# A change to a kernel

A Trainium2 kernel in Tile. Each change is traced through the code before it is run; then its result is given, and at the end why.

## The inputs

From the reference program:

~~~python
D_MODEL = 1024
BATCH = 1
SEQ = 256
DEPTH = 2
D_MIX = D_MODEL
POOL_WIDTH = D_MIX // 4
POOL_WINDOWS = (2, 4, 8, 16)
POOL_GROUP_DIM = POOL_WIDTH // len(POOL_WINDOWS)
NSA_WIDTH = D_MIX - POOL_WIDTH
N_Q_HEADS = 8
HEAD_DIM = NSA_WIDTH // N_Q_HEADS
N_KV_GROUPS = 2
HEADS_PER_GROUP = N_Q_HEADS // N_KV_GROUPS
KV_WIDTH = N_KV_GROUPS * HEAD_DIM
N_BRANCHES = 3
CMP_STRIDE = 16
CMP_BLOCK = 2 * CMP_STRIDE
SLC_BLOCK = 64
N_SELECT = 16
WINDOW = 512
Q_BLOCK = 128
D_FF = 2816
D_IN = POOL_WIDTH + NSA_WIDTH + 6 * KV_WIDTH + N_BRANCHES * N_Q_HEADS
ALPHA = (2.0 * DEPTH) ** 0.25
BETA = (8.0 * DEPTH) ** -0.25
LN_EPS = 1e-5
NEG_BIG = -1e30
SEL_BIG = 1e30
GRID_W = 64
CTX_LEN = 256
HEAD_DIM_2 = 64
A_Q_HEADS = 8
A_KV_HEADS = 2
B_HEADS = 4
B_KEY_DIM = 128
B_VAL_DIM = 128
HGRN_CHUNK = 32
C_HEADS = 16
NA_ROWS = 8
NA_COLS = 16
CONV_W = 3
ROPE_THETA = 10000.0
EPS = 1e-6
ATTN_SCALE = HEAD_DIM_2 ** -0.5
HGRN_SCALE = B_KEY_DIM ** -0.5
N_EVEN = (DEPTH + 1) // 2
def setup_inputs(seed=0):
    out = dict(first_inputs(seed))
    for name, value in second_inputs(seed + 1).items():
        if name != "x":
            out[name + "_2"] = value
    return out
def setup_inputs(seed=0):
    import zlib
    import numpy as np
    out = dict(_drawn_inputs(seed))
    spreads = {}
    factors = {'pool_scale': 8.0,
     'cmp_pos_k': 57.01,
     'cmp_pos_v': 8.0,
     'even_q_norm_2': 6.966,
     'even_k_norm_2': 8.0,
     'odd_rpb_2': 8.0,
     'ffn_conv_b_2': 4.206}
    for name, (base, spread) in spreads.items():
        noise = np.random.default_rng([zlib.crc32(name.encode()), seed]).standard_normal(out[name].shape)
        drawn = base * np.exp(spread * noise) if base else spread * noise
        out[name] = jnp.asarray(drawn.astype(out[name].dtype))
    for name, factor in factors.items():
        out[name] = (out[name] * factor).astype(out[name].dtype)
    return out
~~~

## The kernel

This version passes the check below. Parts that the changes do not touch are left out, as marked.

~~~python
import math
from contextlib import ExitStack
import numpy as np
import concourse.bass as bass
from concourse import mybir
F32 = mybir.dt.float32
F32R = mybir.dt.float32r
I32 = mybir.dt.int32
U8 = mybir.dt.uint8
AF = mybir.ActivationFunctionType
OP = mybir.AluOpType
AX = mybir.AxisListType
D = 1024
S = 256
FF = 2816
NF = FF // 128
JOBS = ((1, 2, 1, 1), (1, 2, 1, 4))
HSTEP = 2
UORDER = (0, 1, 2, 3, 4, 5, 10, 11, 12, 6, 7, 8, 9)
ALPHA = 4.0 ** 0.25
NEG = -1e30
RS_S = 13.340035430855922
RS_Q = ((-4.2429540123997, 5.2677255700648296), (-0.9036901085629149, 1.707548576012267))
class Kern:
    def __init__(self, tc, aps):
        self.tc, self.nc, self.a = tc, tc.nc, aps
        self.n = 0
        self.fence, self.nsplit = None, 0
    def uid(self, s):
        self.n += 1
        return f"{s}_{self.n}"
    def pool(self, name, bufs=1, psum=False, **kw):
        if psum:
            kw = dict(space=bass.MemoryType.PSUM)
        return self.tc.tile_pool(name=self.uid(name), bufs=bufs, reuse_waits="tile", **kw)
    def t(self, pool, shape, tag, dt=F32, bufs=None):
        kw = {} if bufs is None else dict(bufs=bufs)
        return pool.tile(list(shape), dt, tag=tag, name=self.uid(tag), **kw)
    def acc(self):
        return self.t(self.psum, [128, 512], "acc", bufs=4)
    def mm(self):
        return self.t(self.psum, [128, 512], "mm", bufs=self.nmm)
    def xb(self):
        return self.t(self.psum, [128, 512], "xb", bufs=4 - self.nmm)
    def act(self, out, in_, func=AF.Copy, **kw):
        return self.nc.scalar.activation(out, in_, func, **kw)
    def tt(self, out, a, b, op):
        return self.nc.vector.tensor_tensor(out, a, b, op=op)
    def ts(self, out, a, s1, s2, op0, op1=None):
        if op1 is None:
            self.nc.vector.tensor_scalar(out, a, s1, None, op0=op0)
        else:
            self.nc.vector.tensor_scalar(out, a, s1, s2, op0=op0, op1=op1)
    def stt(self, out, a, s, b, op0, op1, **kw):
        return self.nc.vector.scalar_tensor_tensor(out, a, s, b, op0=op0, op1=op1, **kw)
    def mmul(self, out, l, r, start, stop):
        self.nc.tensor.matmul(out, l, r, start=start, stop=stop)
    def tr(self, out, in_):
        p = in_.shape[0]
        self.nc.tensor.transpose(out, in_, self.ident[:p, :p])
    def rsqrt(self, x, n, scale, eps, pool=False):
        sm = self.small
        v, y, a, p, q = (self.t(sm, [128, n], f"rs{c}{n}") for c in "vyapq")
# ... lines 64 to 84 left out
        return y
    def split(self, src, n):
        raw = self.t(self.wp, [128, 1024], "wraw", bufs=4)
        self.nc.sync.dma_start(raw[:, :n], src)
        hi = self.t(self.wp, [128, 1024], "whi", F32R, bufs=self.wbufs)
        lo = self.t(self.wp, [128, 1024], "wlo", F32R, bufs=self.wbufs)
        with ExitStack() as es:
            if self.fence and self.nsplit > 0:
                for i in self.fence:
                    es.enter_context(self.after(i))
                if self.nsplit == 3:
                    self.fence = None
            self.nsplit += 1
            self.act(hi[:, :n], raw[:, :n])
            self.tt(lo[:, :n], raw[:, :n], hi[:, :n].bitcast(F32), OP.subtract)
        return hi, lo
    def after(self, i):
        return self.tc.issue_after(i.ins)
    def set_fence(self, ins):
        self.fence, self.nsplit = ins, 0
    def form_a(self, out, hi, lo, xh, xl, m, c0, c1):
        K = 8
        for k in range(K):
            wh, wl = hi[:, k * m:(k + 1) * m], lo[:, k * m:(k + 1) * m]
            self.mmul(out, wh, xh[:, k, c0:c1], k == 0, False)
            self.mmul(out, wh, xl[:, k, c0:c1], False, False)
            self.mmul(out, wl, xh[:, k, c0:c1], False, k == K - 1)
    def form_b(self, out, xh, xl, wh, wl, start, stop):
        self.mmul(out, xh, wh, start, False)
        self.mmul(out, xl, wh, False, False)
        self.mmul(out, xh, wl, False, stop)
    def hilo(self, hi, lo, src):
        return self.act(hi, src), self.tt(lo, src, hi.bitcast(F32), OP.subtract)
    def setup(self, cst):
# ... lines 119 to 123 left out
        def cut(*shape):
            nonlocal o
            n = int(np.prod(shape))
            v = c[:, o:o + n]
            o += n
            if len(shape) == 2:
                v = v.rearrange("p (a b) -> p a b", a=shape[0])
            return v
# ... lines 132 to 146 left out
    def setup_late(self):
        nc, a = self.nc, self.a
        self.late()
        nc.sync.dma_start(self.cols, a["cols"])
        with self.pool("hm") as hp:
            hm = self.t(hp, [128, 7, 128], "hm")
            nc.sync.dma_start(hm, a["hmask"])
            nc.vector.tensor_copy(self.hmask, hm)
    def col(self, name, i=0, n=1, p=128):
        o = self.coff[name] + i
        return self.cols[:p, o:o + n]
    def bcast_row(self, tile, name, off, n):
        src = self.a[name][off:off + n].partition_broadcast(128)
        self.nc.sync.dma_start(tile, src)
    def to_xt(self, src, xh, xl, t, scale=None, bias=None):
        for kk in range(2):
            ps = self.mm().rearrange("p (k t) -> p k t", k=4)
            for k in range(4):
                j = kk * 4 + k
                if isinstance(src, list):
                    w = src[0].shape[1]
                    self.tr(ps[:, k, :], src[j * 128 // w][:, j * 128 % w:j * 128 % w + 128])
                else:
                    self.tr(ps[:, k, :], src[:, j * 128:(j + 1) * 128])
            ts_ = slice(t * 128, (t + 1) * 128)
            if scale is None:
                last = self.hilo(xh[:, kk * 4:kk * 4 + 4, ts_], xl[:, kk * 4:kk * 4 + 4, ts_], ps)
            else:
                for k in range(0, 4, 2):
                    j = kk * 4 + k
                    xf = self.t(self.tmp, [128, 2, 128], "xf", bufs=4)
                    self.ts(xf[:, 0, :], ps[:, k, :], scale[:, j:j + 1], bias[:, j:j + 1], OP.mult, OP.add)
                    self.act(xf[:, 1, :], ps[:, k + 1, :], AF.Identity, scale=scale[:, j + 1:j + 2],
                             bias=bias[:, j + 1:j + 2])
                    last = self.hilo(xh[:, j:j + 2, ts_], xl[:, j:j + 2, ts_], xf)
        return last
    def ln(self, ys, c, xa, xh, xl, vec, alpha):
        nc = self.nc
        for t in range(2):
# ... lines 186 to 195 left out
            for i in range(4):
                x = xa[:, t, i * 256:(i + 1) * 256]
                if i % 2 == 0:
                    self.ts(x, x, mv[:, 0:1], rs, OP.subtract, OP.mult)
                else:
                    self.act(x, x, AF.Identity, scale=rs, bias=nb)
        if xh is not None:
            for t in range(2):
                last = self.to_xt(xa[:, t, :], xh, xl, t, self.col("ln_g", vec * 8, 8), self.col("ln_b", vec * 8, 8))
            self.set_fence(last)
            self.lnlast = last[1]
        for j in self.jobs:
            self.ctx_unit(j)
        def resid():
            gb, bb = (self.t(self.tmp, [128, 1024], "xn", bufs=2) for _ in range(2))
            self.bcast_row(gb, "ln_rows", vec * 2048, 1024)
            self.bcast_row(bb, "ln_rows", vec * 2048 + 1024, 1024)
            for t in range(2):
                self.stt(xa[:, t, :], xa[:, t, :], alpha, gb, OP.mult, OP.mult)
                self.stt(xa[:, t, :], bb, alpha, xa[:, t, :], OP.mult, OP.add)
        return resid
    def xt_tiles(self, pool, n):
        return (self.t(pool, [128, 8, n], "xh", F32R), self.t(pool, [128, 8, n], "xl", F32R))
    def down(self, src, nk, hfun, jobs=0):
        ys = [[self.acc() for _ in range(2)] for _ in range(2)]
        TAIL = self.wbufs - 1
        tail = []
        def go(k, w, h, t, ns=(0, 1)):
            for n in ns:
                sl = slice(n * 512, (n + 1) * 512)
                ts_ = slice(t * 128, (t + 1) * 128)
                self.form_b(ys[t][n], h[0][:, ts_], h[1][:, ts_], w[0][:, sl], w[1][:, sl], k == 0, k == nk - 1)
        for j in range(nk // 2):
            raw = src[j]
            for i in range(2):
                k = 2 * j + i
                w = self.split(raw[:, i * 1024:(i + 1) * 1024], 1024)
                h = hfun(k)
                if nk == NF and self.side is not None and k < nk - 4:
                    with self.after(h[2]):
                        next(self.side, None)
                if k < nk - TAIL:
                    go(k, w, h, 0)
                    go(k, w, h, 1)
                else:
                    tail.append((k, w, h))
        for t in range(2):
            for n in range(2):
                for k, w, h in tail:
                    go(k, w, h, t, (n,))
        self.jobs = [self.ctx_prep() for _ in range(jobs)]
        return ys
    def hsplit(self, h, n, bufs=5):
        hi = self.t(self.fp, [128, n], "hhi", F32R, bufs=bufs)
        lo = self.t(self.fp, [128, n], "hlo", F32R, bufs=bufs)
        return hi, lo, self.hilo(hi, lo, h)[1]
# ... lines 252 to 274 left out
        for which, src in ((0, kc), (1, vc)):
# ... lines 276 to 316 left out
    def hybrid(self, l, xh, xl, yh, yl, resid):
        nc, a = self.nc, self.a
        with self.pool("mix") as mp, ExitStack() as es:
# ... lines 320 to 330 left out
            gt = self.t(mp, [128, 2, 24], "gt")
            def proj(j, dst, scale=1.0, ps=None):
                raw = a["hyb_a"][l, j]
                ps = self.mm() if ps is None else ps()
                for i in range(2):
                    hi, lo = self.split(raw[:, i * 768:(i + 1) * 768], 768)
                    self.form_a(ps[:96, i * 256:(i + 1) * 256], hi, lo, xh, xl, 96, 0, 256)
                    if j > 1:
                        next(cmp, None)
                    if i == 0:
                        yield
                self.act(dst[:96], ps[:96].rearrange("p (a b) -> p a b", a=2), scale=scale)
                yield
            def run(*gs):
                for g in gs:
                    for _ in g:
                        pass
            def qproj(g, **kw):
                for j in range(2):
                    yield from proj(4 + g * 2 + j, qs[g][:, 2 * j:2 * j + 2, :], 96 ** -0.5, **kw)
# ... lines 351 to 384 left out
    def nsa(self, g, q, ks, kw, vt, kcmp, vblk, gv, yh, yl, mp, fill, jobs):
# ... lines 386 to 405 left out
        for t in range(2):
            L = 128 * (t + 1)
# ... lines 408 to 459 left out
        raw = self.a["hyb_u"][l]
        ps = self.mm()
# ... lines 462 to 482 left out
        for p0, tl, src in ((0, 0, s2[:, 0]), (64, 0, s4[:, 0]), (0, 1, s8), (64, 1, s16)):
            self.tt(w[p0:p0 + 64, tl, :], src[p0:p0 + 64, 16:], self.icnt[p0:p0 + 64, tl, :], OP.mult)
        self.tt(w, w, u[:, :, 16:], OP.subtract)
        ps = self.acc()
        yp = self.t(mp, [128, 2, 256], "yp")
# ... lines 488 to 498 left out
            def resid():
                self.setup_late()
                self.ts(xa, xa, ALPHA, None, OP.mult)
# ... lines 502 to 533 left out
        def load(l, n):
            if l < 2 and (l, n) not in raws:
                raws[l, n] = self.t(mp, [128, 1024], "mraw", bufs=2)
                nc.sync.dma_start(raws[l, n], a["w_mod"][l, n])
# ... lines 538 to 562 left out
    def mod_finish(self, cst):
        mc = self.modc
        for l in range(2):
            for s in range(2):
                nn = 16 if (l == 1 and s == 1) else 48
                o = 16 if (l == 0 and s == 1) else 0
                self.tt(mc[:, l, s, o:nn], mc[:, l, s, o:nn], self.col("b_mod", l * 48 + o, nn - o), OP.add)
        for l in range(2):
            for s in range(2):
                for j in range(2):
                    if (l, s, j) in ((1, 1, 1), (0, 1, 0)):
                        continue
                    self.stt(self.pre[:, l, s, j, :], mc[:, l, s, 8 + 24 * j:16 + 24 * j], 1.0,
                             self.col("norm_pre", (l * 2 + j) * 8, 8), OP.add, OP.mult)
        self.gw = self.t(cst, [128, 2, 2, 2, 8], "gwc")
        for l in range(2):
            for s in range(2 - l):
                for j in range(2):
                    self.tt(self.gw[:, l, s, j, :], mc[:, l, s, 16 + 24 * j:24 + 24 * j],
                            self.col("norm_post", (l * 2 + j) * 8, 8), OP.mult)
    def grow(self, pool, l, s, j):
        g = self.t(pool, [128, 1024], f"grow{s}")
        for kk in range(2):
            ps = self.mm()
            for k in range(4):
                c = self.gw[:, l, s, j, kk * 4 + k:kk * 4 + k + 1]
                self.nc.tensor.transpose(ps[:, k * 128:(k + 1) * 128], c.to_broadcast([128, 128]), self.ident)
            self.act(g[:, kk * 512:(kk + 1) * 512], ps)
        return g
    def pre_norm(self, x, xn, t, l, s, j, xh, xl):
        v = self.t(self.small, [128, 1], "pnv")
        self.act(xn, x, AF.Square, accum_out=v)
        r = self.rsqrt(v, 1, 1.0 / 1024, 1e-6)
        self.act(xn[:, :512], x[:, :512], scale=r)
        self.ts(xn[:, 512:], x[:, 512:], r, None, OP.mult)
        return self.to_xt(xn, xh, xl, t, self.pre[:, l, s, j, :], self.modc[:, l, s, 24 * j:24 * j + 8])
    def pre_norms(self, X, ts, l, j, xh, xl):
        for t in ts:
            xn = self.t(self.tmp, [128, 1024], "xn", bufs=2)
            self.set_fence(self.pre_norm(X[:, t, :], xn, t, l, 0 if t < 2 else 1, j, xh, xl))
    def post_half(self, n, y, g, tmp, v):
        sl = slice(n * 512, (n + 1) * 512)
        self.act(tmp[:, sl], y, AF.Square, accum_out=v[:, n:n + 1])
        self.tt(tmp[:, sl], y, g[:, sl], OP.mult)
    def post_norm(self, X, t, tmp, v):
        w = self.t(self.small, [128, 1], "qnw")
        self.tt(w, v[:, 0:1], v[:, 1:2], OP.add)
        r = self.rsqrt(w, 1, 1.0 / 1024, 1e-6)
        self.stt(X[:, t, :], tmp, r, X[:, t, :], OP.mult, OP.add)
    def post2(self, X, ys, g, yp):
        for t in range(2):
            tmp = self.t(self.tmp, [128, 1024], "xn", bufs=2)
            v = self.t(self.small, [128, 2], "qnv")
            for n in range(2):
                self.post_half(n, ys[t][n], g, tmp, v)
            self.post_norm(X, t, tmp, v)
    def down4(self, X, src, nk, hfun, gs, yp, ntail):
        yt = self.t(yp, [128, 4, 1024], "y4")
        v = self.t(yp, [128, 4, 2], "v4")
        def go(k, w, h, t, ys):
            ts_ = slice(t * 128, (t + 1) * 128)
            self.form_b(ys[t], h[0][:, ts_], h[1][:, ts_], w[0], w[1], k == 0, k == nk - 1)
        for n in range(2):
            ys = [self.acc() for _ in range(4)]
            tail = []
            k = 0
            while k < nk:
                c = min(4, nk - k)
                raw = src[n][:, k * 512:(k + c) * 512]
                for i in range(0, c, 2):
                    w = self.split(raw[:, i * 512:(i + 2) * 512], 1024)
                    for q in range(2):
                        kk = k + i + q
                        h = hfun(kk)
                        wq = [x[:, q * 512:(q + 1) * 512] for x in w]
                        if n == 1 and kk >= nk - ntail:
                            tail.append((kk, wq, h))
                        else:
                            for t in range(4):
                                go(kk, wq, h, t, ys)
                k += c
            for t in range(4):
                for kk, wq, h in tail:
                    go(kk, wq, h, t, ys)
                self.post_half(n, ys[t], gs[t // 2], yt[:, t, :], v[:, t, :])
                if n == 1:
                    self.post_norm(X, t, yt[:, t, :], v[:, t, :])
    def conv_up(self, l, nt, xh, xl, h, fp):
        ns = nt // 256
        a = self.a
        cw = lambda tap, i: self.col("conv_w", (l * 3 + tap) * 44 + i)
        for f in range(NF):
            raw = a["ffn_up"][l, f]
            us = []
            for j in range(2):
                hi, lo = self.split(raw[:, j * 1024:(j + 1) * 1024], 1024)
                ps = self.mm()
                self.form_a(ps[:, :nt], hi, lo, xh, xl, 128, 0, nt)
                i = j * 22 + f
                u = self.t(fp, [128, nt], f"cu{j}", bufs=2)
                self.act(u, ps[:, :nt], AF.Identity, scale=cw(1, i), bias=self.col("conv_b", l * 44 + i))
                uv = u.rearrange("p (s t) -> p s t", s=ns)
                pv = ps[:, :nt].rearrange("p (s t) -> p s t", s=ns)
                self.stt(uv[:, :, 1:], pv[:, :, :255], cw(0, i), uv[:, :, 1:], OP.mult, OP.add)
                self.stt(uv[:, :, :255], pv[:, :, 1:], cw(2, i), uv[:, :, :255], OP.mult, OP.add)
                us.append(u)
            th = self.t(fp, [128, nt], "cth", bufs=2)
            self.act(th, us[1], AF.Tanh, scale=0.5)
            self.stt(th, th, 1.0, us[1], OP.add, OP.mult)
            self.stt(h[:, f, :], th, 0.5, us[0], OP.mult, OP.mult)
    def unit_w(self, u):
        return [self.split(self.a["even_u"][u][:, i * 1024:(i + 1) * 1024], 1024) for i in range(2)]
    def unit(self, u, xh, xl, dst, ws=None):
        ws = self.unit_w(u) if ws is None else ws
        ps = self.xb()
        for i in range(2):
            hi, lo = ws[i]
            if u < 6:
                self.form_a(ps[:, i * 256:(i + 1) * 256], hi, lo, xh, xl, 128, 0, 256)
                continue
            for kk in range(4):
                k = i * 4 + kk
                w = slice(kk * 256, (kk + 1) * 256)
                for t in range(2):
                    ts_ = slice(t * 128, (t + 1) * 128)
                    self.form_b(ps[:, t * 256:(t + 1) * 256], xh[:, k, ts_], xl[:, k, ts_], hi[:, w], lo[:, w],
                                k == 0 and t == 0, k == 7 and t == 1)
        pv = ps.rearrange("p (a b) -> p a b", a=2)
        if u >= 6:
            self.act(dst, pv)
        elif u >= 2:
            self.act(dst, pv, AF.Tanh, scale=0.5)
            self.ts(dst, dst, 0.5, 0.5, OP.mult, OP.add)
        else:
            th = self.t(self.tmp, [128, 2, 256], "uth")
            self.act(th, pv, AF.Tanh, scale=0.5)
            self.stt(dst, th, 1.0, pv, OP.add, OP.mult)
    def unit_dst(self, u, q, F, pb, pa, T):
        tt, ts_ = slice(2 * T, 2 * T + 2), slice(T * 256, (T + 1) * 256)
        if u < 6:
            d, j = divmod(u, 2)
            hs = slice(2 * j, 2 * j + 2)
            return q[:, hs, ts_] if d == 0 else F[:, d - 1, T, hs, :]
        if u < 10:
            return pb[:, tt, (u - 6) * 256:(u - 5) * 256]
        return pa[:, tt, (u - 10) * 256:(u - 9) * 256]
    def ctx_prep(self):
        u = self.nunit
        self.nunit += 1
        return u, self.unit_w(u)
    def ctx_unit(self, job=None):
        u, ws = self.ctx_prep() if job is None else job
        d = self.t(self.cxp, [128, 2, 256], "ud")
        self.unit(u, *self.cx, d, ws)
        self.nc.sync.dma_start(self.spill[u], d)
    def even(self, X):
        nc, a = self.nc, self.a
        with self.pool("ep") as eb:
            pb = self.t(eb, [128, 4, 1024], "ptokb")
            pa = self.t(eb, [128, 4, 768], "ptoka")
            self.even_mix(X, pa, pb)
            with self.pool("po") as yp:
                xh, xl = self.xt_tiles(yp, 512)
                for t in (2, 3, 0, 1):
                    self.to_xt([pa[:, t, :512], pb[:, t, 512:]], xh, xl, t)
                gs = [self.grow(yp, 0, s, 0) for s in range(2)]
                self.down4(X, a["even_o"], 8, lambda k: (xh[:, k, :], xl[:, k, :]), gs, yp, 6)
    def even_mix(self, X, pa, pb):
        nc, a = self.nc, self.a
        with self.pool("ev") as ep, self.pool("hg") as hp, ExitStack() as es:
            q = self.t(ep, [128, 4, 512], "hq")
            F = self.t(ep, [128, 2, 2, 4, 256], "hf")
            with self.pool("xt") as xp:
                xh, xl = self.xt_tiles(xp, 256)
                self.pre_norms(X, range(2), 0, 0, xh, xl)
                while self.nunit < 13:
                    self.ctx_unit()
                for u in range(13):
                    nc.sync.dma_start(self.unit_dst(u, q, F, pb, pa, 1), self.spill[u])
                self.cxs.close()
                ap = es.enter_context(self.pool("ap", side="right"))
                hg = self.hgrn(X, q, F, pb, hp)
                at = self.attn_tiles(ap)
                pc = self.attn_prep(pa, (2, 3), *at, ap)
                pl = self.attn_prep(pa, (0, 1), *at, ap)
                for u in UORDER:
                    self.unit(u, xh, xl, self.unit_dst(u, q, F, pb, pa, 0))
                    for _ in range(HSTEP):
                        next(hg, None)
                    next(pc, None)
                    if u in UORDER[-4:]:
                        next(pl, None)
            for _ in pc:
                pass
            with self.pool("aa") as ap:
                hs = self.attn_heads(pa, pl, *at[1:], ap)
                for _ in hs:
                    next(hg, None)
                for _ in hg:
                    pass
        nc.sync.dma_start(X[:, 2:4, :], a["ctx"])
    def proj_b(self, src, w, nn, dst, xh, xl):
        for n in range(nn):
            ps = [self.acc() for _ in range(4)]
            for j in range(2):
                raw = src[n][:, j * 4 * w:(j + 1) * 4 * w]
                for i in range(2):
                    hi, lo = self.split(raw[:, i * 2 * w:(i + 1) * 2 * w], 2 * w)
                    for kk in range(2):
                        kx = j * 4 + i * 2 + kk
                        for t in range(4):
                            ts_ = slice(t * 128, (t + 1) * 128)
                            self.form_b(ps[t][:, :w], xh[:, kx, ts_], xl[:, kx, ts_], hi[:, kk * w:(kk + 1) * w],
                                        lo[:, kk * w:(kk + 1) * w], kx == 0, kx == 7)
            for t in range(4):
                self.act(dst[:, t, n * w:(n + 1) * w], ps[t][:, :w])
    def attn_tiles(self, ep):
        wr = self.t(ep, [128, 640], "qkw")
        self.bcast_row(wr, "qk_norm", 0, 640)
        return wr, self.t(ep, [128, 4, 512], "qT"), self.t(ep, [128, 512], "kT")
    def attn_prep(self, pt, ts, wr, qT, kT, ep):
        nc = self.nc
        e = nc.gpsimd
        kps = self.acc()
        for i, t in enumerate(ts):
            jk = self.t(ep, [128, 640], "rope")
# ... lines 789 to 818 left out
        nc.vector.tensor_copy(kT[:, ts[0] * 128:(ts[1] + 1) * 128], kps[:, :256])
    def attn_heads(self, pt, prep, qT, kT, ep):
        nc = self.nc
        for t in (2, 3, 0, 1):
# ... lines 823 to 839 left out
    def softmax_pv(self, ep, sp, nk, l, o, vfun):
        m = self.t(ep, [128, 1], "am", bufs=6)
        self.nc.vector.tensor_reduce(m, sp, axis=AX.X, op=OP.max, negate=True)
        P = self.t(ep, [128, 512], "aP", bufs=3)
        self.act(P[:, :nk * 128], sp, AF.Exp, bias=m, accum_out=l)
        self.pv(ep, P, nk, o, vfun)
    def pv(self, ep, P, nk, o, vfun):
        pp = self.acc()
        for kk in range(nk):
            self.tr(pp[:, kk * 128:(kk + 1) * 128], P[:, kk * 128:(kk + 1) * 128])
        pT = self.t(ep, [128, 512], "apT", bufs=3)
        self.act(pT[:, :nk * 128], pp[:, :nk * 128])
        for kk in range(nk):
            self.mmul(o, pT[:, kk * 128:(kk + 1) * 128], vfun(kk), kk == 0, kk == nk - 1)
    def hgrn(self, X, q, F, pb, ep):
# ... lines 855 to 860 left out
        kk = X[:, 2:4, :].rearrange("p d (h t) -> p d h t", h=4)
        PR = (slice(0, 2), slice(2, 4))
        def pick(v, off, *dims):
            return bass.AP(v.tensor, v.offset + off, [v.ap[0]] + [list(x) for x in dims])
        for st in (1, 0):
            T0 = st * 256
            sl = slice(T0, T0 + 256)
            A = self.t(ep, [128, 4, 2, 256], "hA")
# ... lines 869 to 871 left out
            def diag_view(ap, j, p):
                return ap[:, PR[p], j * 384:j * 384 + 128]
# ... lines 874 to 946 left out
            for j in range(2):
                t = st * 2 + j
                o = self.mm()
                for h in range(4):
                    oh = o[:, h * 128:(h + 1) * 128]
                    for sj in range(2):
                        self.mmul(oh, A[:, h, sj, j * 128:(j + 1) * 128],
                                  pb[:, st * 2 + sj, h * 128:(h + 1) * 128], sj == 0, st == 1 and sj == 1)
                    if st == 0:
                        for d in range(2):
# ... lines 957 to 961 left out
                r = self.rsqrt(v, 4, 1.0 / 128, 1e-6)
                bg = pb[:, t, 512:]
                y = self.t(ep, [128, 512], "hy")
                yv = y.rearrange("p (h d) -> p h d", h=4)
                self.tt(yv, o.rearrange("p (h d) -> p h d", h=4), r[:, :, None].to_broadcast([128, 4, 128]), OP.mult)
                self.stt(yv, yv, 0.5, ow[:, None, :].to_broadcast([128, 4, 128]), OP.mult, OP.mult)
                jk = self.t(ep, [128, 512], "hkT", bufs=2)
                self.act(jk, bg, AF.Tanh, scale=0.5)
                self.stt(jk, jk, 1.0, bg, OP.add, OP.mult)
                self.tt(bg, y, jk, OP.mult)
                yield
    def odd(self, X, ytok):
        nc, a = self.nc, self.a
        with self.pool("od") as ep:
            xh, xl = self.xt_tiles(ep, 512)
            self.pre_norms(X, range(4), 1, 0, xh, xl)
            vt = self.t(ep, [128, 4, 1024], "ovt")
            self.proj_b(a["odd_v"], 512, 2, vt, xh, xl)
            for hg in range(2):
                os = lss = None
                for j in range(hg * 4, hg * 4 + 4):
                    kT = self.t(ep, [128, 512], "okT", bufs=3)
                    qT = self.t(ep, [128, 256], "oqT", bufs=3)
                    raw = a["odd_a"][j]
                    for i in range(2):
                        hi, lo = self.split(raw[:, i * 1024:(i + 1) * 1024], 1024)
                        ps = self.xb()
                        n = 512 if i == 0 else 256
                        self.form_a(ps[:, :n], hi, lo, xh, xl, 128, 0, n)
                        if i == 0:
                            self.act(kT, ps)
                        else:
                            self.act(qT, ps[:, :256], scale=0.125)
                    if os is None:
                        os = [self.acc(), self.acc()]
                        lss = [self.t(ep, [128, 8], "ols", bufs=4) for _ in range(2)]
                    bt = self.t(ep, [128, 2, 2, 256], "rpb", bufs=2)
                    nc.sync.dma_start(bt.rearrange("p a b c -> p (a b c)"), a["rpb"][j])
                    for hh in range(2):
                        h = 2 * j + hh
                        p0 = hh * 64
                        hq = h % 8
                        for t in range(2):
                            sp = self.mm()
                            self.mmul(sp, qT[p0:p0 + 64, t * 128:(t + 1) * 128], kT[p0:p0 + 64, :], True, True)
                            P = self.t(ep, [128, 512], "oP", bufs=4)
                            m = self.t(ep, [128, 2], "om", bufs=6)
                            nc.vector.tensor_tensor_reduce(P[:, :256], sp[:, :256], bt[:, hh, t, :], -1.0, -NEG,
                                                           op0=OP.add, op1=OP.min, accum_out=m[:, 0:1])
                            nc.vector.tensor_reduce(m[:, 1:2], sp[:, 256:], axis=AX.X, op=OP.max, negate=True)
                            self.tt(m[:, 0:1], m[:, 0:1], m[:, 1:2], OP.min)
                            l2 = self.t(ep, [128, 2], "ol2", bufs=6)
                            self.act(P[:, :256], P[:, :256], AF.Exp, scale=-1.0, bias=m[:, 0:1], accum_out=l2[:, 0:1])
                            self.act(P[:, 256:], sp[:, 256:], AF.Exp, bias=m[:, 0:1], accum_out=l2[:, 1:2])
                            self.tt(lss[t][:, hq:hq + 1], l2[:, 0:1], l2[:, 1:2], OP.add)
                            self.pv(ep, P, 4, os[t][:, hq * 64:(hq + 1) * 64],
                                    lambda kk: vt[:, kk, h * 64:(h + 1) * 64])
                for t in range(2):
                    nc.vector.reciprocal(lss[t], lss[t])
                    self.tt(ytok[:, t, hg * 512:(hg + 1) * 512].rearrange("p (h d) -> p h d", d=64),
                            os[t].rearrange("p (h d) -> p h d", d=64),
                            lss[t][:, :, None].to_broadcast([128, 8, 64]), OP.mult)
    def ffn2(self, X, l, nt):
        a = self.a
        with self.pool("fh") as fp:
            self.fp = fp
            h = self.t(fp, [128, NF, nt], "h")
            with self.pool("fx") as xp:
                xh, xl = self.xt_tiles(xp, nt)
                self.pre_norms(X, range(nt // 128), l, 1, xh, xl)
                self.conv_up(l, nt, xh, xl, h, xp)
            with self.pool("fo") as yp:
                self.fp = yp
                gs = [self.grow(yp, l, s, 1) for s in range(nt // 256)]
                if nt == 512:
                    self.down4(X, a["ffn_d0"], NF, lambda k: self.hsplit(h[:, k, :], nt, 8), gs, yp, 6)
                else:
                    ys = self.down(a["ffn_d1"], NF, lambda k: self.hsplit(h[:, k, :], nt, 5))
                    self.post2(X, ys, gs[0], yp)
    def odd_layer(self, X):
        nc, a = self.nc, self.a
        with self.pool("oy") as yp:
            ytok = self.t(yp, [128, 2, 1024], "ytok")
            self.odd(X, ytok)
            with self.pool("ox") as xp:
                xh, xl = self.xt_tiles(xp, 256)
                for t in range(2):
                    self.to_xt(ytok[:, t, :], xh, xl, t)
                g = self.grow(xp, 1, 0, 0)
                ys = self.down(a["odd_o"], 8, lambda k: (xh[:, k, :], xl[:, k, :]))
                self.post2(X, ys, g, xp)
    def build(self):
        nc, a = self.nc, self.a
        with self.pool("cst") as cst, self.pool("small", bufs=4) as small, self.pool("tmp") as tmp:
            self.small, self.tmp = small, tmp
            X = self.t(cst, [128, 4, 1024], "X")
# ... lines 1058 to 1060 left out
            with self.pool("w") as wp:
                self.wp, self.wbufs, self.nunit = wp, 4, 0
                with self.pool("ps1", psum=True) as psum:
                    self.psum, self.nmm = psum, 2
                    with ExitStack() as self.cxs:
                        self.cxp = self.cxs.enter_context(self.pool("cx", side="right"))
                        sp = self.cxs.enter_context(self.tc.tile_pool(name="sp", bufs=1, space=bass.MemoryType.DRAM))
                        self.spill = sp.tile([13, 128, 2, 256], F32, tag="spill", name="spill")
                        with self.pool("mod") as mp:
                            self.side = self.mod_steps(X, cst, mp)
                            self.block1(X)
                            for _ in self.side:
                                pass
                            self.side = None
                            self.mod_finish(cst)
                        self.even(X)
                with self.pool("ps3", psum=True) as psum:
                    self.psum, self.nmm = psum, 4
                    self.ffn2(X, 0, 512)
                with self.pool("ps4", psum=True) as psum:
                    self.psum, self.nmm = psum, 2
                    self.odd_layer(X)
                with self.pool("ps5", psum=True) as psum:
                    self.psum, self.nmm = psum, 4
                    self.ffn2(X, 1, 256)
                for t in range(2):
                    nc.sync.dma_start(a["out"][:, t, :], X[:, t, :])
COLS = [("ln_g", 48), ("ln_b", 48), ("pool_scale", 4), ("cmp_pos", 128), ("b_mod", 96),
        ("norm_pre", 32), ("norm_post", 32), ("conv_w", 264), ("conv_b", 88)]
def _consts():
    f = np.float32
# ... lines 1092 to 1113 left out
def _lay(i):
    c = np.ascontiguousarray
    def fa(w, m):
        k, n = w.shape
        return w.reshape(k // 128, 128, n // m, m).transpose(2, 1, 0, 3)
    def colv(v):
        v = v.reshape(-1, v.shape[-1] // 128, 128)
        return v.transpose(2, 0, 1).reshape(128, -1)
    def kout(w):
        return w.reshape(-1, 2, 128, 1024).transpose(0, 2, 1, 3).reshape(-1, 128, 2048)
    def pair(g, u):
        return np.stack([fa(g, 128), fa(u, 128)], axis=2).reshape(-1, 128, 2048)
    L = range(2)
# ... lines 1127 to 1160 left out
    parts = [colv(ln[:, 0]), colv(ln[:, 1]), colv(i["pool_scale"]), pos.reshape(128, -1), colv(i["b_mod_2"]),
             colv(npre), colv(npost), colv(i["ffn_conv_w_2"]), colv(i["ffn_conv_b_2"])]
# ... lines 1163 to 1175 left out
    o["qk_norm"] = c(np.concatenate([np.tile(i["even_q_norm_2"][0], 8), np.tile(i["even_k_norm_2"][0], 2)]))
    o["out_norm"] = c(i["hgrn_out_norm_2"][0])
    wq = i["odd_w_qkv_2"][0]
# ... lines 1179 to 1195 left out
def kernel(**inputs):
    import concourse.bacc as _bacc
    import concourse.tile as _tile
    from concourse.bass_utils import run_bass_kernel_spmd as _run
    arrays = _lay({k: np.asarray(v) for k, v in inputs.items()})
    nc = _bacc.Bacc("TRN2", target_bir_lowering=False, num_devices=1)
    aps = {k: nc.dram_tensor(k, v.shape, mybir.dt.from_np(v.dtype), kind="ExternalInput").ap() for k, v in arrays.items()}
    aps["out"] = nc.dram_tensor("out", (128, 2, 1024), F32, kind="ExternalOutput").ap()
    with _tile.TileContext(nc) as tc:
        Kern(tc, aps).build()
    r = _run(nc, [arrays], core_ids=[0])
    return np.ascontiguousarray(r.results[0]["out"].transpose(1, 0, 2)).reshape(1, S, D)
~~~

## The check

Each version is built for the chip and then run in the instruction-level simulator with its race detector on. The run must end, and the outputs must be finite and agree with the reference within bounds. A version can fail by a data race, a semaphore race, a deadlock, NaN or inf, wrong values, a read of memory that it has not written, or a refusal by the build. The simulator fills memory that was never written with NaN and refuses most reads of bytes that still belong to an earlier tile. Tile gives a tile its slot at its first write; tiles of one tag take their slots in the order in which the code first writes them, while other ready work may be reordered; a deadlock over slots is found when the kernel is built. The race detector takes semaphore waits and drains, with what follows from them, as order. Queue order serves between TensorE's matmuls and transposes, except in the row-tile case below; on another engine it does not order a compute instruction's write after an earlier compute instruction's read, whatever the distance. It also counts as data races, when nothing orders them, two engines on one PSUM bank and 32-partition quadrant, reads included; two matmuls from different row tiles of one tiling mode into one bank and quadrant; and two Pool instructions in which different Q7 cores both read or both write the same 16 partitions, the cores being counted from each operand's start partition. A wait on an engine's compute instruction covers its earlier compute instructions. Most reads of SBUF or PSUM bytes last written under another tensor's name are refused, padding included.

## Change 1, to the kernel above

~~~diff
--- before.py
+++ after.py
@@ -14,7 +14,7 @@
 S = 256
 FF = 2816
 NF = FF // 128
-JOBS = ((1, 2, 1, 1), (1, 2, 1, 4))
+JOBS = ((1, 1, 1, 1), (1, 1, 1, 6))
 HSTEP = 2
 UORDER = (0, 1, 2, 3, 4, 5, 10, 11, 12, 6, 7, 8, 9)
 ALPHA = 4.0 ** 0.25
@@ -158,9 +158,9 @@
     def bcast_row(self, tile, name, off, n):
         src = self.a[name][off:off + n].partition_broadcast(128)
         self.nc.sync.dma_start(tile, src)
-    def to_xt(self, src, xh, xl, t, scale=None, bias=None):
+    def to_xt(self, src, xh, xl, t, scale=None, bias=None, psum=None):
         for kk in range(2):
-            ps = self.mm().rearrange("p (k t) -> p k t", k=4)
+            ps = (psum or self.mm)().rearrange("p (k t) -> p k t", k=4)
             for k in range(4):
                 j = kk * 4 + k
                 if isinstance(src, list):
@@ -599,7 +599,7 @@
     def pre_norms(self, X, ts, l, j, xh, xl):
         for t in ts:
             xn = self.t(self.tmp, [128, 1024], "xn", bufs=2)
-            self.set_fence(self.pre_norm(X[:, t, :], xn, t, l, 0 if t < 2 else 1, j, xh, xl))
+            self.set_fence(self.pre_norm(X[:, t, :], xn, t % 2, l, t // 2, j, xh, xl))
     def post_half(self, n, y, g, tmp, v):
         sl = slice(n * 512, (n + 1) * 512)
         self.act(tmp[:, sl], y, AF.Square, accum_out=v[:, n:n + 1])
@@ -616,60 +616,61 @@
             for n in range(2):
                 self.post_half(n, ys[t][n], g, tmp, v)
             self.post_norm(X, t, tmp, v)
-    def down4(self, X, src, nk, hfun, gs, yp, ntail):
+    def down4(self, X, src, nk, prep, pick, gs, yp, ntail, banks, done):
         yt = self.t(yp, [128, 4, 1024], "y4")
         v = self.t(yp, [128, 4, 2], "v4")
+        order = (2, 3, 0, 1)
         def go(k, w, h, t, ys):
-            ts_ = slice(t * 128, (t + 1) * 128)
-            self.form_b(ys[t], h[0][:, ts_], h[1][:, ts_], w[0], w[1], k == 0, k == nk - 1)
+            self.form_b(ys[t], *pick(h, t), w[0], w[1], k == 0, k == nk - 1)
         for n in range(2):
-            ys = [self.acc() for _ in range(4)]
+            ys = {t: banks(n, t)() for t in order}
             tail = []
-            k = 0
-            while k < nk:
-                c = min(4, nk - k)
-                raw = src[n][:, k * 512:(k + c) * 512]
-                for i in range(0, c, 2):
-                    w = self.split(raw[:, i * 512:(i + 2) * 512], 1024)
-                    for q in range(2):
-                        kk = k + i + q
-                        h = hfun(kk)
-                        wq = [x[:, q * 512:(q + 1) * 512] for x in w]
-                        if n == 1 and kk >= nk - ntail:
-                            tail.append((kk, wq, h))
-                        else:
-                            for t in range(4):
-                                go(kk, wq, h, t, ys)
-                k += c
-            for t in range(4):
+            for k in range(0, nk, 2):
+                w = self.split(src[n][:, k * 512:(k + 2) * 512], 1024)
+                for q in range(2):
+                    h = prep(k + q)
+                    wq = [x[:, q * 512:(q + 1) * 512] for x in w]
+                    if k >= nk - ntail[n]:
+                        tail.append((k + q, wq, h))
+                    else:
+                        for t in order:
+                            go(k + q, wq, h, t, ys)
+            for t in order:
                 for kk, wq, h in tail:
                     go(kk, wq, h, t, ys)
                 self.post_half(n, ys[t], gs[t // 2], yt[:, t, :], v[:, t, :])
                 if n == 1:
                     self.post_norm(X, t, yt[:, t, :], v[:, t, :])
-    def conv_up(self, l, nt, xh, xl, h, fp):
+                    done(t)
+    def conv_up(self, l, nt, parts, h, fp):
+        a = self.a
+        for f0, nf in [(0, 2)] + [(f, 1) for f in range(2, NF)]:
+            ws = [self.split(a["ffn_up"][l, f0 + i // 2][:, i % 2 * 1024:(i % 2 + 1) * 1024], 1024)
+                  for i in range(2 * nf)]
+            ps = [self.mm() for _ in ws]
+            for xh, xl, c in parts:
+                for w, p in zip(ws, ps):
+                    self.form_a(p[:, c:c + 256], *w, xh, xl, 128, 0, 256)
+            for i in range(nf):
+                self.conv(l, f0 + i, nt, ps[2 * i:2 * i + 2], h, fp)
+    def conv(self, l, f, nt, pss, h, fp):
         ns = nt // 256
-        a = self.a
         cw = lambda tap, i: self.col("conv_w", (l * 3 + tap) * 44 + i)
-        for f in range(NF):
-            raw = a["ffn_up"][l, f]
-            us = []
-            for j in range(2):
-                hi, lo = self.split(raw[:, j * 1024:(j + 1) * 1024], 1024)
-                ps = self.mm()
-                self.form_a(ps[:, :nt], hi, lo, xh, xl, 128, 0, nt)
-                i = j * 22 + f
-                u = self.t(fp, [128, nt], f"cu{j}", bufs=2)
-                self.act(u, ps[:, :nt], AF.Identity, scale=cw(1, i), bias=self.col("conv_b", l * 44 + i))
-                uv = u.rearrange("p (s t) -> p s t", s=ns)
-                pv = ps[:, :nt].rearrange("p (s t) -> p s t", s=ns)
-                self.stt(uv[:, :, 1:], pv[:, :, :255], cw(0, i), uv[:, :, 1:], OP.mult, OP.add)
-                self.stt(uv[:, :, :255], pv[:, :, 1:], cw(2, i), uv[:, :, :255], OP.mult, OP.add)
-                us.append(u)
-            th = self.t(fp, [128, nt], "cth", bufs=2)
-            self.act(th, us[1], AF.Tanh, scale=0.5)
-            self.stt(th, th, 1.0, us[1], OP.add, OP.mult)
-            self.stt(h[:, f, :], th, 0.5, us[0], OP.mult, OP.mult)
+        us = []
+        for j in range(2):
+            i = j * 22 + f
+            ps = pss[j]
+            u = self.t(fp, [128, nt], f"cu{j}", bufs=2)
+            self.act(u, ps[:, :nt], AF.Identity, scale=cw(1, i), bias=self.col("conv_b", l * 44 + i))
+            uv = u.rearrange("p (s t) -> p s t", s=ns)
+            pv = ps[:, :nt].rearrange("p (s t) -> p s t", s=ns)
+            self.stt(uv[:, :, 1:], pv[:, :, :255], cw(0, i), uv[:, :, 1:], OP.mult, OP.add)
+            self.stt(uv[:, :, :255], pv[:, :, 1:], cw(2, i), uv[:, :, :255], OP.mult, OP.add)
+            us.append(u)
+        th = self.t(fp, [128, nt], "cth", bufs=2)
+        self.act(th, us[1], AF.Tanh, scale=0.5)
+        self.stt(th, th, 1.0, us[1], OP.add, OP.mult)
+        self.stt(h[:, f, :], th, 0.5, us[0], OP.mult, OP.mult)
     def unit_w(self, u):
         return [self.split(self.a["even_u"][u][:, i * 1024:(i + 1) * 1024], 1024) for i in range(2)]
     def unit(self, u, xh, xl, dst, ws=None):
@@ -715,18 +716,26 @@
         d = self.t(self.cxp, [128, 2, 256], "ud")
         self.unit(u, *self.cx, d, ws)
         self.nc.sync.dma_start(self.spill[u], d)
+    def ctx_ahead(self, X, l, j):
+        self.ctxp = ExitStack()
+        x = self.xt_tiles(self.ctxp.enter_context(self.pool("xc", side="right")), 256)
+        return x, lambda t: t >= 2 and self.pre_norms(X, (t,), l, j, *x)
     def even(self, X):
         nc, a = self.nc, self.a
         with self.pool("ep") as eb:
             pb = self.t(eb, [128, 4, 1024], "ptokb")
             pa = self.t(eb, [128, 4, 768], "ptoka")
             self.even_mix(X, pa, pb)
+            xc, done = self.ctx_ahead(X, 0, 1)
             with self.pool("po") as yp:
-                xh, xl = self.xt_tiles(yp, 512)
+                xs = [self.xt_tiles(yp, 256) for _ in range(2)]
+                gs = [self.grow(yp, 0, s, 0) for s in range(2)]
                 for t in (2, 3, 0, 1):
-                    self.to_xt([pa[:, t, :512], pb[:, t, 512:]], xh, xl, t)
-                gs = [self.grow(yp, 0, s, 0) for s in range(2)]
-                self.down4(X, a["even_o"], 8, lambda k: (xh[:, k, :], xl[:, k, :]), gs, yp, 6)
+                    self.to_xt([pa[:, t, :512], pb[:, t, 512:]], *xs[t // 2], t % 2, psum=self.mm if t > 1 else self.xb)
+                self.down4(X, a["even_o"], 8, lambda k: k,
+                           lambda k, t: [x[:, k, t % 2 * 128:(t % 2 + 1) * 128] for x in xs[t // 2]],
+                           gs, yp, (8, 8), lambda n, t: self.mm if t > 1 else self.acc, done)
+        return xc
     def even_mix(self, X, pa, pb):
         nc, a = self.nc, self.a
         with self.pool("ev") as ep, self.pool("hg") as hp, ExitStack() as es:
@@ -761,21 +770,17 @@
                 for _ in hg:
                     pass
         nc.sync.dma_start(X[:, 2:4, :], a["ctx"])
-    def proj_b(self, src, w, nn, dst, xh, xl):
-        for n in range(nn):
-            ps = [self.acc() for _ in range(4)]
-            for j in range(2):
-                raw = src[n][:, j * 4 * w:(j + 1) * 4 * w]
-                for i in range(2):
-                    hi, lo = self.split(raw[:, i * 2 * w:(i + 1) * 2 * w], 2 * w)
-                    for kk in range(2):
-                        kx = j * 4 + i * 2 + kk
-                        for t in range(4):
-                            ts_ = slice(t * 128, (t + 1) * 128)
-                            self.form_b(ps[t][:, :w], xh[:, kx, ts_], xl[:, kx, ts_], hi[:, kk * w:(kk + 1) * w],
-                                        lo[:, kk * w:(kk + 1) * w], kx == 0, kx == 7)
-            for t in range(4):
-                self.act(dst[:, t, n * w:(n + 1) * w], ps[t][:, :w])
+    def odd_v(self, vt, x, xc):
+        for n in range(2):
+            ws = [self.split(self.a["odd_v"][n][:, i * 1024:(i + 1) * 1024], 1024) for i in range(4)]
+            for t0, xp in ((2, xc), (0, x)):
+                ps = [self.acc(), self.acc()]
+                for k in range(8):
+                    w = [y[:, k % 2 * 512:(k % 2 + 1) * 512] for y in ws[k // 2]]
+                    for t in range(2):
+                        self.form_b(ps[t], *(y[:, k, t * 128:(t + 1) * 128] for y in xp), *w, k == 0, k == 7)
+                for t in range(2):
+                    self.act(vt[:, t0 + t, n * 512:(n + 1) * 512], ps[t])
     def attn_tiles(self, ep):
         wr = self.t(ep, [128, 640], "qkw")
         self.bcast_row(wr, "qk_norm", 0, 640)
@@ -970,13 +975,13 @@
                 self.stt(jk, jk, 1.0, bg, OP.add, OP.mult)
                 self.tt(bg, y, jk, OP.mult)
                 yield
-    def odd(self, X, ytok):
+    def odd(self, X, ytok, xc):
         nc, a = self.nc, self.a
         with self.pool("od") as ep:
-            xh, xl = self.xt_tiles(ep, 512)
-            self.pre_norms(X, range(4), 1, 0, xh, xl)
+            x = self.xt_tiles(ep, 256)
+            self.pre_norms(X, range(2), 1, 0, *x)
             vt = self.t(ep, [128, 4, 1024], "ovt")
-            self.proj_b(a["odd_v"], 512, 2, vt, xh, xl)
+            self.odd_v(vt, x, xc)
             for hg in range(2):
                 os = lss = None
                 for j in range(hg * 4, hg * 4 + 4):
@@ -986,8 +991,9 @@
                     for i in range(2):
                         hi, lo = self.split(raw[:, i * 1024:(i + 1) * 1024], 1024)
                         ps = self.xb()
-                        n = 512 if i == 0 else 256
-                        self.form_a(ps[:, :n], hi, lo, xh, xl, 128, 0, n)
+                        if i == 0:
+                            self.form_a(ps[:, 256:], hi, lo, *xc, 128, 0, 256)
+                        self.form_a(ps[:, :256], hi, lo, *x, 128, 0, 256)
                         if i == 0:
                             self.act(kT, ps)
                         else:
@@ -1021,28 +1027,35 @@
                     self.tt(ytok[:, t, hg * 512:(hg + 1) * 512].rearrange("p (h d) -> p h d", d=64),
                             os[t].rearrange("p (h d) -> p h d", d=64),
                             lss[t][:, :, None].to_broadcast([128, 8, 64]), OP.mult)
-    def ffn2(self, X, l, nt):
+    def ffn2(self, X, l, xc=None):
         a = self.a
+        nt = 256 if xc is None else 512
         with self.pool("fh") as fp:
             self.fp = fp
             h = self.t(fp, [128, NF, nt], "h")
             with self.pool("fx") as xp:
-                xh, xl = self.xt_tiles(xp, nt)
-                self.pre_norms(X, range(nt // 128), l, 1, xh, xl)
-                self.conv_up(l, nt, xh, xl, h, xp)
+                x = self.xt_tiles(xp, 256)
+                self.pre_norms(X, range(2), l, 1, *x)
+                self.conv_up(l, nt, [(*x, 0)] if xc is None else [(*xc, 256), (*x, 0)], h, xp)
             with self.pool("fo") as yp:
                 self.fp = yp
                 gs = [self.grow(yp, l, s, 1) for s in range(nt // 256)]
-                if nt == 512:
-                    self.down4(X, a["ffn_d0"], NF, lambda k: self.hsplit(h[:, k, :], nt, 8), gs, yp, 6)
+                if xc is not None:
+                    self.ctxp.close()
+                    xc, done = self.ctx_ahead(X, 1, 0)
+                    self.down4(X, a["ffn_d0"], NF, lambda k: self.hsplit(h[:, k, :], nt, 8),
+                               lambda h, t: [x[:, t * 128:(t + 1) * 128] for x in h[:2]],
+                               gs, yp, (0, 6), lambda n, t: self.mm if n else self.acc, done)
                 else:
                     ys = self.down(a["ffn_d1"], NF, lambda k: self.hsplit(h[:, k, :], nt, 5))
                     self.post2(X, ys, gs[0], yp)
-    def odd_layer(self, X):
+        return xc
+    def odd_layer(self, X, xc):
         nc, a = self.nc, self.a
         with self.pool("oy") as yp:
             ytok = self.t(yp, [128, 2, 1024], "ytok")
-            self.odd(X, ytok)
+            self.odd(X, ytok, xc)
+            self.ctxp.close()
             with self.pool("ox") as xp:
                 xh, xl = self.xt_tiles(xp, 256)
                 for t in range(2):
@@ -1073,16 +1086,16 @@
                                 pass
                             self.side = None
                             self.mod_finish(cst)
-                        self.even(X)
+                        xc = self.even(X)
                 with self.pool("ps3", psum=True) as psum:
                     self.psum, self.nmm = psum, 4
-                    self.ffn2(X, 0, 512)
+                    xc = self.ffn2(X, 0, xc)
                 with self.pool("ps4", psum=True) as psum:
                     self.psum, self.nmm = psum, 2
-                    self.odd_layer(X)
+                    self.odd_layer(X, xc)
                 with self.pool("ps5", psum=True) as psum:
                     self.psum, self.nmm = psum, 4
-                    self.ffn2(X, 1, 256)
+                    self.ffn2(X, 1)
                 for t in range(2):
                     nc.sync.dma_start(a["out"][:, t, :], X[:, t, :])
 COLS = [("ln_g", 48), ("ln_b", 48), ("pool_scale", 4), ("cmp_pos", 128), ("b_mod", 96),
~~~

### Trace

1. The diff, hunk by hunk.
 - `JOBS`: the counts per phase change, while the sum stays 13 (5+8 becomes 4+9).
 - `to_xt`: gains `psum=`, which chooses the PSUM tag (`mm` by default).
 - `pre_norms`: the column slot becomes `t % 2` and the stream `t // 2`.
 - `down4`: takes `prep`, `pick`, a tail count per `n`, `banks` and `done`; the token order is (2, 3, 0, 1).
 - `conv_up`: the first trip covers two f, with four splits and four `mm` tiles; the matmuls go in parts at column 256, then 0. `conv` is split out.
 - `ctx_ahead`: a right-side pool "xc" with `xh`/`xl` [128, 8, 256], and a `done` callback.
 - `even`, `odd_v`, `odd`, `ffn2`, `odd_layer`, `build`: pass `xc` along.

2. JOBS. `self.jobs = [self.ctx_prep() for _ in range(jobs)]` makes two splits per job, on `whi`/`wlo` with four slots. Does 6 jobs (12 splits) deadlock if it reaches `down`? Splits 5 to 12 wait for units that read the earlier ones. Those units come in `ln`: `for j in self.jobs: self.ctx_unit(j)`. Unit 0 needs splits 1 and 2 only, an `xb` slot and `ud`; none of these needs split 5. The earlier count of 4 already gave eight splits on four slots. The uses of `JOBS`, `nsa` and `hybrid` are left out in part, so the assignment per phase is not visible. `nunit` rises by one per prep, and `while self.nunit < 13` covers a shortfall; the sum of 13 does not overrun `spill` [13, ...]. Nothing printed fails here.

3. `pre_norms` indices. With t = 0, 1: column t, stream 0, as before. With t = 2, 3: columns 0, 1 of a 256-wide tile, stream 1. Every printed caller now passes 256-wide tiles: `even_mix`, `ctx_ahead`, `ffn2`, `odd`. `ctx_norm` is left out. Are the modulation vectors present? The even call (l=0, s=1, j=1) reads `pre[:, 0, 1, 1]`; the skips are only (1,1,1) and (0,1,0), so it is written. The ffn2 call (l=1, s=1, j=0) reads `pre[:, 1, 1, 0]` and `modc[:, 1, 1, 0:8]`; `nn = 16` covers them.

4. `even`, data. `xs[0]` receives t = 0, 1 and `xs[1]` receives t = 2, 3, at `t % 2`; eight k blocks × two column halves fill each tile. `pick` reads `x[:, k, t % 2 * 128 ...]` of `xs[t // 2]`, matching. With nk = 8 and ntail 8, `k >= 0` always holds, so all four splits per n stay in the tail: exactly the four slots. Does n = 1 stall? Its first split waits until every t of n = 0 has read the weights, and n = 0 needs no further split. Start is kk = 0 and stop kk = 7 on one full bank per t, so no group shares a bank.

5. `even`, PSUM slots. In `ps1`, `nmm` = 2: `mm` 2, `xb` 2, `acc` 4. `ys` holds t = 2, 3 in `mm` and t = 0, 1 in `acc`. In n = 1 the callback `done(2)` asks for two more `mm` tiles while `ys[3]` already exists as an object. Is that a cycle? Slots go at first write. Code order is: the tail into `ys[2]`, `post_half`, `post_norm`, transposes into A, then B, then the tail into `ys[3]`. A depends on X[:, 2], hence on `ys[2]` only; it takes the second slot, B takes the one `post_half` releases, and `ys[3]` takes A's after the `xf` reads. No edge goes from A or B to `ys[3]`; the order of first writes closes this.

6. `ffn2` layer 0, `down4`. `ps3` has `mm` 4, `acc` 4, `xb` 0; nothing there calls `xb` (`to_xt` defaults to `mm`). n = 0 uses four `acc`, n = 1 four `mm`, all first written at k = 0. With ntail 6 the condition takes k = 16, 18, 20: six h pairs (eight `hhi` slots) and three splits (four slots). At k = 0 and a middle k = 8, `go` runs over (2, 3, 0, 1); the last, k = 21, has stop true in the tail. With ntail 0, `k >= 22` never holds and the tail is empty. `done(2)` needs `mm` tiles with all four held: `ys[2]` was released by `post_half`, so A takes that slot and B follows after A's reads or after `ys[3]`. No cycle. The split columns `k * 512:(k + 2) * 512` equal the former ones; 22 is even.

7. `conv_up`. First trip: `ws` are f = 0 and 1, halves 0 and 1; `ps` has four tiles. The xc part writes `p[:, 256:512]`, and then the x part writes `p[:, 0:256]` with start at k = 0. The Trainium skill's PSUM page says `first_mm` clears bits, not data, over the whole bank. Does the second start harm the first half? Only if the xc group is still open. Its 24 matmuls come first in code for each bank, and both groups write the same `mm` tile. TensorE queue order holds between them, and the bits are not used again for the closed columns. The fence puts splits 1 to 3 behind the `hilo` of `pre_norms` t = 1, which needs no split: no cycle. Later trips use two tiles. For l = 1, parts is `[(*x, 0)]` and `conv` reads only `:256`, which is written. `conv` itself repeats the old arithmetic, with `ps[:, :512]` fully written for l = 0.

8. `odd_v` and `odd`. Split i covers k = 2i, 2i+1, the old `kx` layout. Per n four splits fill the four slots; both parts read all four and then release them. Four `acc` tiles per n, each a whole bank; `vt` rows 2, 3 come from `xc`, rows 0, 1 from `x`. In `odd`, i = 0 fills both halves before `self.act(kT, ps)`; i = 1 writes and reads `:256`. The order of k tokens is x first, ctx at 256, as before. The two starts in one bank are the case of step 7.

9. Lifetime of `xc`. The right pool opens after `even_mix`, whose `es` has closed "ap" and where `self.cxs.close()` has closed "cx"; so the right side is free of those. Its readers are in `conv_up`; `self.ctxp.close()` comes in "fo", after them, and the second `ctx_ahead` opens there. Could the new `xh` overwrite bytes still read? The allocator's waits cover the old readers (`reuse_waits="tile"`), and all 8 × 256 columns are rewritten under the new name by t = 2 and t = 3 before `odd` reads. The second pool closes after `odd`. Closing a right pool inside a deeper left pool is what `cxs` does also; the left stack is unaffected.

10. Space. Each `xc` is 2 × 8 × 256 × 4 B = 16 KiB. In `fx` and `odd` it replaces half of a 32 KiB pair, net zero. In "po" and "fo" it adds 16 KiB: "fo" holds h 44, gs 8, hhi/hlo 32, y4 16, xc 16, w 48 = 164 KiB, plus X 16 and the parts of cst, tmp and small that are not all printed. The usable limit is about 208 KiB by the Trainium skill's SBUF page; the total cannot be formed, because the constant tiles are left out. Roughly 28 KiB remains after X for cols (about 3), xn 8, xf 4, uth 2 and the small tiles, which plausibly fits.

11. Engines and operands. No new instruction type appears: F32R operands of matmuls come from `hilo` or `split`, PSUM reads are by ACT and DVE, and each transpose target is fp32. `psum or self.mm` is a bound method, callable. `done` reads X[:, t] after `post_norm` wrote it, an access Tile orders.

12. Weighing. No fault follows from the printed lines. The riskiest new access is the extra `mm` tiles of `done(2)` amid the live `ys`; it closes on the order of first writes in steps 5 and 6. The second risk is the space in "fo". The forecast is a pass, with some doubt for space and the left-out users of `JOBS`.

Verdict before the run: it passes the check (chance of passing: 80 in 100).

### Result

The version deadlocked.

~~~text
DeadlockException: Deadlock detected!
Tile whi_2680_15177 (needed by I-15179, InstActivation from kernel.py::46) is waiting for a slot of tag 'whi' of pool 'w_8' (bufs=4); all of that tag's slots are held by whi_2664_15045, whi_2667_15051, whi_2670_15057, whi_2673_15063.
Tile wraw_2773_15566 (needed by I-15567, InstDMACopy from kernel.py::88) is waiting for a slot of tag 'wraw' of pool 'w_8' (bufs=4); all of that tag's slots are held by wraw_2679_15175, wraw_2682_15181, wraw_2685_15187, wraw_2688_15193.
Tile xh_2639_14951 (needed by I-15014, InstActivation from kernel.py::46) is waiting for a slot of tag 'xh' of pool 'po_2638' (bufs=1); all of that tag's slots are held by xh_2641_14953.
Tile xb_2655_15023 (needed by I-15024, InstMatmult from kernel.py::60) is waiting for a slot of tag 'xb' of pool 'ps1_9' (bufs=2); all of that tag's slots are held by xb_2653_15009, xb_2654_15016.
If the tiles on a line above must be live at the same time, raise bufs= for their tag or give some of them another tag.
  line 1217, in kernel: with _tile.TileContext(nc) as tc:
~~~

## Trying a fix

The `xh` line is the root. `even` now builds `xs` by two `xt_tiles(yp, 256)` calls, but pool "po" has bufs=1, so two tiles share one `xh` slot, and likewise `xl`. The loop over (2, 3, 0, 1) writes `xs[1]` (`xh_2641`) first; its readers are in `down4`. `xs[0]` (`xh_2639`) cannot start, so t = 0 keeps `xb_2653` and `xb_2654`, and t = 1 waits for `xb_2655`. The n = 0 tails for t = 0, 1 hold the four `whi` slots; `whi_2680`, split 1 of n = 1, waits, and the four raws of n = 1 block `wraw_2773`. n = 1 needs `xs[1]`. Both pairs must live together: give these two tags two slots here only. Other printed `xt_tiles` calls make one pair per pool.

~~~diff
--- before.py
+++ after.py
@@ -215,6 +215,6 @@
                 self.stt(xa[:, t, :], bb, alpha, xa[:, t, :], OP.mult, OP.add)
         return resid
-    def xt_tiles(self, pool, n):
-        return (self.t(pool, [128, 8, n], "xh", F32R), self.t(pool, [128, 8, n], "xl", F32R))
+    def xt_tiles(self, pool, n, bufs=None):
+        return (self.t(pool, [128, 8, n], "xh", F32R, bufs=bufs), self.t(pool, [128, 8, n], "xl", F32R, bufs=bufs))
     def down(self, src, nk, hfun, jobs=0):
         ys = [[self.acc() for _ in range(2)] for _ in range(2)]
@@ -729,5 +729,5 @@
             xc, done = self.ctx_ahead(X, 0, 1)
             with self.pool("po") as yp:
-                xs = [self.xt_tiles(yp, 256) for _ in range(2)]
+                xs = [self.xt_tiles(yp, 256, bufs=2) for _ in range(2)]
                 gs = [self.grow(yp, 0, s, 0) for s in range(2)]
                 for t in (2, 3, 0, 1):
~~~

Both pairs get their slots, so the transposes of t = 0 and 1 release `xb`, the n = 0 tails release `whi`, and the chain clears. Two slots of two 8 KiB tiles make 32 KiB, what the former 512-wide pair took. In "po" the new `xc` still adds 16 KiB, but "fo" is the larger phase. Later slot cycles or a space refusal may have been hidden; the printed order of first writes shows none. Chance of passing: 84 in 100.

The patched version passed the check.

The run confirms that the two slots close the deadlock and that no later slot cycle, race, space refusal or wrong value was hidden behind it for this check; the patched version was not run on a chip. `xs[1]` keeps its slots until n = 1 has read it, the first split of n = 1 waits for the n = 0 tails of t = 0 and 1 to release `whi`, and those tails wait for `xs[0]`. The patch cures the fault by giving two live pairs the storage they need. It adds no order and gives up no part of the change, only the 16 KiB that sharing one slot would have kept in "po".

## Why change 1 failed

Tiles of one tag in one pool share its `bufs` slots, and a slot passes on only after the readers of the tile in it. The message states the count, and `pool(self, name, bufs=1, ...)` sets it. Before the change `even` made one 512-column pair, so all four t shared one tile per tag and nothing waited for a second.

On a chip. The build stops while the instructions are being ordered, so no program exists and nothing reaches a chip.

The trace in hindsight. Step 4 went wrong. It followed indices ("`xs[0]` receives t = 0, 1 and `xs[1]` receives t = 2, 3") and took both as separate storage, without counting slots of tag "xh" in pool "po". It counted weight slots and said "n = 0 needs no further split", but n = 0 does need `xs[0]`, which had no slot, so its answer on whether n = 1 stalls fell with it.

Step 9 checked the lifetime of `xc` only, and step 5 traced the `mm` tiles of `done`. No step counted the "xh" and "xl" slots that the two live `xs` pairs need at once.

Step 10 missed it too: its "In "po" and "fo" it adds 16 KiB" is false for "po". There the failing version has slots for one 256-column pair of 16 KiB in place of the former 32 KiB, so that with `xc` the sum stays the same; the 16 KiB are added only in the patched version.

The printed code showed it: `t` passes no `bufs` when it is `None`, the tags "xh" and "xl" are fixed, and `down4` reads both tiles in both n.

Step 12's "No fault follows from the printed lines" is therefore false.

To carry over. When one wide tile is split into several of one tag in one pool, count the tiles of that tag that must be live at once against the slots that `bufs` gives the tag, and ask whether a later reader of a tile that holds a slot depends on a tile that still waits for one.
